# A change to a kernel

A Trainium2 kernel in raw Bass. Each change is traced through the code before it is run; then its result is given, and at the end why.

## The inputs

From the reference program:

~~~python
D_MODEL = 1024
BATCH = 1
SEQ = 2048
DEPTH = 1
HEAD_DIM = 64
MIX_WIDTH = D_MODEL
ATTN_WIDTH = MIX_WIDTH // 2
ATTN_Q_HEADS = ATTN_WIDTH // HEAD_DIM
ATTN_KV_HEADS = 2
KV_WIDTH = ATTN_KV_HEADS * HEAD_DIM
WINDOW = 128
ATTN_BLOCK = 128
RWKV_WIDTH = MIX_WIDTH // 4
RWKV_HEADS = RWKV_WIDTH // HEAD_DIM
DECAY_LORA = 64
ICLR_LORA = 64
RWKV_LN_EPS = 64e-5
GLA_VAL_WIDTH = MIX_WIDTH // 4
GLA_HEADS = 4
GLA_VAL_DIM = GLA_VAL_WIDTH // GLA_HEADS
GLA_KEY_WIDTH = GLA_VAL_WIDTH // 2
GLA_KEY_DIM = GLA_KEY_WIDTH // GLA_HEADS
GLA_GATE_LORA = 16
GLA_GATE_NORMALIZER = 16.0
GLA_CHUNK = 64
IN_SPLITS = (ATTN_WIDTH, KV_WIDTH, KV_WIDTH, ATTN_WIDTH,
             3 * RWKV_WIDTH, RWKV_WIDTH,
             GLA_KEY_WIDTH, GLA_KEY_WIDTH, GLA_VAL_WIDTH, GLA_VAL_WIDTH)
IN_WIDTH = 2 * ATTN_WIDTH + 2 * KV_WIDTH + 4 * RWKV_WIDTH + 2 * GLA_KEY_WIDTH + 2 * GLA_VAL_WIDTH
NORM_EPS = 1e-6
CHUNK = 64
Q_BLOCK = 128
EPS = 1e-6
N_HEADS_A = 8
N_KV_A = 2
N_IDX_HEADS = 8
def setup_inputs(seed=0):
    out = dict(first_inputs(seed))
    for name, value in second_inputs(seed + 1).items():
        if name != "x":
            out[name + "_2"] = value
    return out
def setup_inputs(seed=0):
    import zlib
    import numpy as np
    out = dict(_drawn_inputs(seed))
    spreads = {}
    factors = {'norm_post': 3.296,
     'attn_sinks': 8.0,
     'rwkv_mu_w': 8.0,
     'rwkv_mu_a': 2.94,
     'rwkv_w1': 3.865,
     'rwkv_w2': 3.975,
     'rwkv_a0': 6.757,
     'rwkv_k_k': 8.0,
     'rwkv_k_a': 4.717,
     'rwkv_ln_w': 5.855,
     'rwkv_ln_b': 8.0,
     'gla_gk_b': 5.833,
     'gla_norm_w': 5.874,
     'norm_g_2': 6.221,
     'merge_bias_2': 8.0,
     'q_norm_g_2': 8.0,
     'k_norm_g_2': 8.0}
    for name, (base, spread) in spreads.items():
        noise = np.random.default_rng([zlib.crc32(name.encode()), seed]).standard_normal(out[name].shape)
        drawn = base * np.exp(spread * noise) if base else spread * noise
        out[name] = __import__('jax').numpy.asarray(drawn.astype(out[name].dtype))
    for name, factor in factors.items():
        out[name] = (out[name] * factor).astype(out[name].dtype)
    return out
~~~

## The kernel

This version passes the check below. Parts that the changes do not touch are left out, as marked.

~~~python
import concourse.bass as bass
from concourse import mybir
from contextlib import ExitStack
import itertools
import numpy as np
F32 = mybir.dt.float32
I32 = mybir.dt.int32
U32 = mybir.dt.uint32
ALU = mybir.AluOpType
ACT = mybir.ActivationFunctionType
AX = mybir.AxisListType
P = 128
# ... lines 13 to 15 left out
TILES = SEQ // P
HEAD = 64
# ... lines 18 to 61 left out
def spread(ap, shape):
    return ap.broadcast_to(shape)
# ... lines 64 to 75 left out
    for which, quarter in ((0, 0.25), (1, 0.0)):
# ... lines 77 to 89 left out
def first_projections(nc, A, arena, w_rest, tables, stage1, keep, const, ahead):
    scale_ch, shift_ch = keep["scale_ch"], keep["shift_ch"]
    ident = const["ident"]
    with ExitStack() as ctx:
        sb = lambda n, s: ctx.enter_context(nc.sbuf_tensor("p1_" + n, s, F32))
        S = Signals(nc, "p1")
        B = [ctx.enter_context(nc.psum_tensor(f"p1_bank{i}", [P, 512], F32)) for i in range(8)]
# ... lines 97 to 107 left out
        flat = lambda ap: ap.rearrange("p a b -> p (a b)")
# ... lines 109 to 127 left out
        place = lambda c: moved[c] if c in moved else c + GK1 if c >= C_GQ else c
# ... lines 129 to 233 left out
                ch.link(nc.gpsimd.tensor_scalar(less, ahead["rows"][:, 1, :], -1.0, 1.0, ALU.mult, ALU.add))
# ... lines 235 to 545 left out
L_K, L_V, L_TOKV, L_SG, L_END = 0, 128, 256, 512, 768
# ... lines 547 to 549 left out
def mixers(nc, A, stage1, x1, arena, arena_loaded, x_early, keep, const, ahead, x, x1_stored):
    ident = const["ident"]
    with ExitStack() as ctx:
        sb = lambda n, s: ctx.enter_context(nc.sbuf_tensor("b1_" + n, s, F32))
        S = Signals(nc, "b1")
        banks8 = ctx.enter_context(nc.psum_tensor("b1_banks", [P, 8, 512], F32))
        RING, (ZB, XYB, STATE, OUT) = [banks8[:, i, :] for i in range(4)], [banks8[:, i, :] for i in range(4, 8)]
        rows, ahead_rows = sb("rows", [P, 3, R_W]), ahead["rows"]
# ... lines 558 to 567 left out
        late = sb("late", [P, 3, L_END])
# ... lines 569 to 572 left out
        pT = sb("pT", [P, 4, 4, P])
        am, nm, den = sb("am", [P, A_HEADS]), sb("nm", [P, A_HEADS]), sb("den", [P, A_HEADS])
# ... lines 575 to 592 left out
        flat = lambda ap: ap.rearrange("p a b -> p (a b)")
        rows_of = lambda t: slice(t * P, (t + 1) * P)
# ... lines 595 to 619 left out
        with nc.Block() as block:
# ... lines 621 to 678 left out
            def _(pool):
# ... lines 680 to 688 left out
                def key(n):
                    T = Staged(n)
# ... lines 691 to 696 left out
                def bonus_terms(n):
                    T = Staged(n)
# ... lines 699 to 702 left out
                def level_distances(n):
                    T = Staged(n)
# ... lines 705 to 729 left out
                def rwkv_terms(n):
                    T = Staged(n)
# ... lines 732 to 797 left out
            def _(pe):
# ... lines 799 to 925 left out
                def scores(n, pair_at):
                    T = Staged(n)
# ... lines 928 to 952 left out
                def gla_round(n, turn):
                    T = Staged(n)
# ... lines 955 to 958 left out
                    for l in range(4 * turn, 4 * turn + 4):
                        for h in range(G_HEADS):
                            r = slice(32 * h, 32 * h + 32)
                            keys, queries = (T.gkT[r, :], T.gqT[r, :]) if l == 0 else (gkl[r, l - 1, :], gql[r, l - 1, :])
# ... lines 963 to 968 left out
                def gla_out(n):
                    T = Staged(n)
# ... lines 971 to 979 left out
                def dense(n, piece):
                    half = piece // 4
                    if piece == 0:
                        pe.wait_ge(S["att_gated"], n + 1)
                        if n == 0:
                            pe.wait_ge(S["wout_loaded"], 16 * (KD // 2 + 1))
                    if piece % 4 == 0:
                        from_one(pe, S["r_taken"], 2 * n + half)
                    if piece == 2:
                        pe.wait_ge(S["yt1_taken"], n + 1)
                    for k in range(2 * (piece % 4), 2 * (piece % 4) + 2):
                        part = ys[:, n % 3, k * P:(k + 1) * P] if k < 4 else yT[:, k - 4, :]
                        last = mm(OUT[:, :], part, wout[:, k, half * 512:(half + 1) * 512], start=(k == 0), stop=(k == KD - 1))
                    if piece % 4 == 3:
                        last.then_inc(S["out_done"], 1)
# ... lines 995 to 1069 left out
            def _(act):
# ... lines 1071 to 1093 left out
                def level_exps(n):
                    T = Staged(n)
# ... lines 1096 to 1113 left out
                def exponentials(n, g):
                    act.wait_ge(S["max_ready"], n + 1)
                    first = 0 if n else P
# ... lines 1117 to 1120 left out
                def probabilities(n, j):
                    if j == 0:
                        act.wait_ge(S["den_ready"], n + 1)
                    first = 0 if n else P
# ... lines 1125 to 1128 left out
                def turned_probs(n, j):
                    act.wait_ge(S[f"prob{j}_done"], n + 1)
                    from_one(act, S["attT_done"], n)
                    first = 0 if n else 1
# ... lines 1133 to 1145 left out
                def gla_blocks(n):
                    act.wait_ge(S["gla1_part"], n + 1)
                    src = banks8[:, 0:4, :]
# ... lines 1149 to 1214 left out
            def _(dve):
# ... lines 1216 to 1219 left out
                def key_squares(n):
                    T = Staged(n)
# ... lines 1222 to 1250 left out
                def scaled_levels(n):
                    T = Staged(n)
# ... lines 1253 to 1257 left out
                def take_grams(n):
# ... lines 1259 to 1263 left out
                    for j in range(2):
                        dst = Gs[:, n % 2].rearrange("p k (q j) w t -> p k q j (w t)", j=2)[:, :, :, j]
# ... lines 1266 to 1302 left out
                def biased(n, pair_at):
# ... lines 1304 to 1310 left out
                    first = 0 if n else P
# ... lines 1312 to 1341 left out
                def turned_probs(n, j):
                    dve.wait_ge(S[f"prob{j}_done"], n + 1)
                    from_one(dve, S["attT_done"], n)
                    first = 0 if n else 1
                    part = lambda ap: ap[:, :, first:, :]
                    v.tensor_copy(part(pT[:, j, :, :].rearrange("p (e x) t -> p e x t", x=2)), part(bank_of(f"prob{j}", n).rearrange("p (e x t) -> p e x t", x=2, t=P))).then_inc(S[f"prob{j}_taken"], 1)
                def denominators(n):
                    dve.wait_ge(S["sink_exp"], n + 1)
                    ch.link(tt(den[:, :], den[:, :], am[:, :], ALU.add))
                    v.reciprocal(den[:, :], den[:, :]).then_inc(S["den_ready"], 1)
# ... lines 1352 to 1382 left out
                def out_sum(n):
                    dve.wait_ge(S["r_taken"], 2 * n + 2)
                    dve.wait_ge(S["out_rstd"], n + 1)
                    dve.wait_ge(S["x_loaded"], 16 * (n + 1))
                    stt(x[:, :], r[:, :], osum[:, 2:3], x[:, :], ALU.mult, ALU.add).then_inc(S["x1_ready"], 1)
# ... lines 1388 to 1456 left out
A2_HEADS, A2_KV = 8, 2
# ... lines 1458 to 1465 left out
T_QT, T_QI, T_W, T_ZA, T_BT, T_G, T_KT = 0, 512, 768, 768, 1280, 1792, 3840
# ... lines 1467 to 1476 left out
PAIRS = TILES // 2
# ... lines 1478 to 1493 left out
    return sum(len(s.units) for s in SLOTS[:j])
# ... lines 1495 to 1507 left out
def plan():
    dense = [("D", n, s / 2) for n in range(TILES) for s in range(12)] + [("D", TILES, s / 2) for s in range(0, 6, 2)]
# ... lines 1510 to 1512 left out
    order, at, pe, act, dve, done = [], 0, 0.0, 0.0, 0.0, (-1, 0)
    for step in dense:
        order.append(step)
        kind, n, s = step
        if kind == "D":
            pe, done = pe + 3.6, (n, s)
# ... lines 1519 to 1553 left out
def projections(nc, A, x1, arena, head_loaded, x_early, rest, stage, hTd, chosen, combined, KT, VC, tables, early, const, spare_rows, first_at, pr, x1_stored, gates_stored):
    ident = const["ident"]
    with ExitStack() as ctx:
        sb = lambda n, s: ctx.enter_context(nc.sbuf_tensor("p2_" + n, s, F32))
        S = Signals(nc, "p2")
        B = [ctx.enter_context(nc.psum_tensor(f"p2_bank{i}", [P, 512], F32)) for i in range(8)]
        FRONT, RING = B[0:4], B[4:8]
# ... lines 1561 to 1585 left out
        flat = lambda ap: ap.rearrange("p a b -> p (a b)")
        rows_of = lambda t: slice(t * P, (t + 1) * P)
# ... lines 1588 to 1599 left out
        with nc.Block() as block:
            @block.sync
            def _(sp):
# ... lines 1603 to 1625 left out
                def fetch_piece(e):
# ... lines 1627 to 1630 left out
                    load = lambda dst, src: sp.dma_start(dst, src).then_inc(S["piece_loaded"], 16)
# ... lines 1632 to 1763 left out
            def _(pe):
# ... lines 1765 to 1793 left out
                def turn_qk(n):
                    pe.wait_ge(S["qk_ready"], n + 1)
                    bank = bank_for("q_turn", n)
                    turned = flat(qk[:, :, :])
# ... lines 1798 to 1814 left out
                def loaded(name, n):
# ... lines 1816 to 1849 left out
                for kind, n, s in PLAN:
# ... lines 1851 to 1869 left out
                    if kind == "X":
# ... lines 1871 to 1875 left out
                        for q, head, kb in slot.units[s]:
                            at, width = blocks(slot.a)[kb]
                            rows = slice(32 * q, 32 * q + 32)
# ... lines 1879 to 1881 left out
            def _(act):
# ... lines 1883 to 1908 left out
                load = lambda dst, src: act.dma_start(dst, src).then_inc(S["early_loaded"], 16)
# ... lines 1910 to 1916 left out
                for kind, n, s in PLAN:
                    if kind == "D" and s == 0:
                        if n > 0:
                            act.wait_ge(S["zb_done"], n)
                            from_one(act, S["mix_taken"], n - 1)
                            f(flat(zb[:, :, :]), bank_of("zb", n - 1)[:, :], ACT.Silu).then_inc(S["zb_taken"], 1)
# ... lines 1923 to 1966 left out
            def _(dve):
# ... lines 1968 to 2025 left out
                def pool_u(n):
# ... lines 2027 to 2044 left out
                    tt(w1[:, :, 0:P], w2[:, :, HIST:], u[:, :, HIST:], ALU.subtract).then_inc(S["pooled_ready"], 1)
# ... lines 2046 to 2054 left out
                def index_sums(slot, m):
                    before = 4 * units_before(slot.j)
                    for q, head, kb in slot.units[m]:
# ... lines 2058 to 2064 left out
                        else:
                            dve.wait_ge(S["summed"], before + earlier[-1] + 1)
# ... lines 2067 to 2111 left out
                for kind, n, s in PLAN:
# ... lines 2113 to 2135 left out
                    if kind == "H" and SLOTS[n].b is not None:
                        if s == 0:
                            dve.wait_ge(S["act_halved"], n)
                        if s < SELECT_STEPS - 2:
                            for k in halvings(s, HALVINGS - ACT_HALVINGS, SELECT_STEPS - 2):
                                halve(SLOTS[n], ACT_HALVINGS + k)
                        elif s == SELECT_STEPS - 2:
                            candidates(SLOTS[n])
                        else:
                            select(SLOTS[n])
# ... lines 2146 to 2152 stand in the diff
def blocks_before(step):
    return sum(len(blocks(ORDER[k // PAIRS_A])) for k in range(step))
HALVES = (1, 2, 6, 7, 4, 5, 3)
# ... lines 2156 to 2192 stand in the diff
    with ExitStack() as ctx:
        sb = lambda n, s: ctx.enter_context(nc.sbuf_tensor("at_" + n, s, F32))
        S = Signals(nc, "at")
        B = [ctx.enter_context(nc.psum_tensor(f"at_bank{i}", [P, 512], F32)) for i in range(8)]
        FRONT, TURNED, OUT, SPARE = B[0:4], B[4:6], B[6], (B[7], B[2], B[3])
        qT, bias = sb("qT", [P, 2, 4, P]), sb("bias", [P, 2, SEQ])
        za, rest = sb("za", [P, 512]), sb("rest", [P, 2, T_KT - T_BT])
        s, pT = sb("s", [P, 2, 2, SEQ]), sb("pT", [P, 2, TILES, P])
        mx, nm = sb("mx", [P, 2, 4]), sb("nm", [P, 2, 8])
        den, rnum, rden = sb("den", [P, 2, 8]), sb("rnum", [P, 8]), sb("rden", [P, 8, HEAD])
        zR, aT = sb("zR", [P, 4, P]), sb("aT", [P, 2, 4, P])
        y, yb, o = sb("y", [P, 2, 2, 512]), sb("yb", [P, 2, 2, 512]), sb("o", [P, 2, D])
        T, Sy = sb("T", [P, 4, 256]), sb("Sy", [P, 4, 512])
        flat = lambda ap: ap.rearrange("p a b -> p (a b)")
        rows_of = lambda t: slice(t * P, (t + 1) * P)
        qT_of = lambda n: qT[:, n % 2, :, :] if n else first_at[:, 0:512].rearrange("p (c t) -> p c t", t=P)
# ... lines 2209 to 2215 stand in the diff
                eng.wait_ge(sem, count)
        with nc.Block() as block:
            @block.sync
            def _(sp):
                load = lambda name, dst, src: sp.dma_start(dst, src).then_inc(S[name], 16)
                def fetch_tile(n):
                    t = ORDER[n]
                    load(f"qT_loaded{n % 2}", flat(qT[:, n % 2, :, :]), stage[rows_of(t), T_QT:T_QI])
                    load(f"bias_loaded{n % 2}", bias[:, n % 2, 0:(t + 1) * P], chosen[rows_of(t), 0:(t + 1) * P])
                def fetch_za(n):
                    for g in range(A2_KV):
                        for e in range(2):
                            dst = za[64 * g:64 * g + 64, :].rearrange("p (c e t) -> p e c t", e=2, t=P)[:, e]
                            src = stage[ORDER[n] * P + 64 * e:ORDER[n] * P + 64 * e + 64, T_ZA + 256 * g:T_ZA + 256 * g + 256]
# ... lines 2230 to 2236 stand in the diff
                        load("rest_loaded", rest[:, e, :], stage[rows_of(ORDER[2 * m + e]), T_BT:T_KT])
                def fetch_x(m):
                    from_one(sp, S["out_stored"], 32 * m)
                    for e in range(2):
# ... lines 2241 to 2249 stand in the diff
                for k in range(RING_W):
# ... lines 2251 to 2271 stand in the diff
                tt = nc.gpsimd.tensor_tensor
                def halves_of_b(m):
                    pool.wait_ge(S["rest_loaded"], 32 * (m + 1))
                    if m > 0:
                        pool.wait_ge(S["spare_done"], place["a3", m - 1] + 1)
                    half = lambda e, k: rest[:, e, 256 * k:256 * k + 256]
                    moving_sums(half)
                def halves_of_a(m):
                    pool.wait_ge(S["aT_ready"], 2 * m + 2)
                    pool.wait_ge(S["spare_done"], place["b3", m] + 1)
                    half = lambda e, k: flat(aT[:, e, 2 * k:2 * k + 2, :])
                    moving_sums(half)
                def moving_sums(half):
# ... lines 2285 to 2287 left out
                    tt(T[:, 3, :], T[:, 1, :], half(0, 1), ALU.subtract).then_inc(S["T_ready"], 1)
                def stationary_sums(m):
                    pool.wait_ge(S["y_added"], 4 * m + 4)
                    from_one(pool, S["spare_done"], place["p3", m - 1] + 1 if m > 0 else 0)
                    y11, y12, y21, y22 = (y[:, e, k, :] for e in range(2) for k in range(2))
                    ch.link(tt(Sy[:, 0, :], y21, y22, ALU.add))
                    ch.link(tt(Sy[:, 1, :], Sy[:, 0, :], y11, ALU.subtract))
                    tt(Sy[:, 2, :], y11, y21, ALU.subtract)
                    tt(Sy[:, 3, :], y12, Sy[:, 1, :], ALU.subtract).then_inc(S["Sy_ready"], 1)
                WHERE = {"1": (0, 0), "2": (0, 0), "4": (0, 1), "5": (1, 1), "3": (1, 0)}
                def gated_b(name, m):
                    e, half = WHERE[name[1]]
                    pool.wait_ge(S["spare_taken"], place[name, m] + 1)
                    tt(yb[:, e, half, :], yb[:, e, half, :], gate("b", e, half), ALU.mult).then_inc(S["yb_ready"], 1)
                def gated_a(name, m):
                    e, half = WHERE[name[1]]
                    pool.wait_ge(S["spare_taken"], place[name, m] + 1)
                    pool.wait_ge(S["yb_ready"], 4 * m + 4)
# ... lines 2306 to 2312 stand in the diff
                    pool.wait_ge(S["x_loaded"], 32 * (m + 1))
                    tt(o[:, e, c], o[:, e, c], part, ALU.add).then_inc(S["o_added"], 1)
                def store(m, e, added):
# ... lines 2316 to 2343 stand in the diff
                def spare_for(name, of):
                    from_one(pe, S["spare_taken"], USES.free[name, of])
                    bank = USES.bank[name, of]
                    if bank:
                        pe.wait_ge(S["masked"], 2 * LATE_BLOCK)
                    return SPARE[bank]
                def scores(step):
                    n, c = step // PAIRS_A, step % PAIRS_A
                    if c == 0 and n > 0:
# ... lines 2353 to 2359 stand in the diff
                            last = mm(FRONT[front_of(j) + g][:, 0:w], qT_of(n)[rows, c, :], KT[rows, at:at + w], start=True, stop=True)
                        last.then_inc(S["scores"], 1)
                        yield
                def turn_probabilities(step):
                    n, c = step // PAIRS_A, step % PAIRS_A
                    nb = len(blocks(ORDER[n]))
                    for g in range(2):
                        pe.wait_ge(S["probs"], 2 * step + g + 1)
                        for kb, (at, w) in enumerate(blocks(ORDER[n])):
                            j = 2 * blocks_before(step) + g * nb + kb
# ... lines 2370 to 2372 left out
                            last.then_inc(S["turned"], 1)
                            if (g * nb + kb) % 2:
                                yield
                def values(step):
                    n, c = step // PAIRS_A, step % PAIRS_A
                    pe.wait_ge(S["pT_taken"], 2 * blocks_before(step + 1))
                    if c == 0:
                        from_one(pe, S["aT_ready"], n)
                    for kt in range(ORDER[n] + 1):
                        for g in range(2):
                            last = mm(OUT[64 * g:64 * g + 64, c * P:(c + 1) * P], VC[:, kt, 64 * g:64 * g + 64], pT[:, g, kt, :],
                                      start=(kt == 0), stop=(kt == ORDER[n]))
                    last.then_inc(S["pv_done"], 1)
                def turn_denominators(n):
                    bank = spare_for("d", n)
                    pe.wait_ge(S["rden_ready"], n + 1)
                    for c in range(PAIRS_A):
# ... lines 2390 to 2408 stand in the diff
                        pe.wait_ge(S["T_ready"], 2 * m + (1 if name[0] == "b" else 2))
                        src = T[:, {5: 0, 6: 1, 7: 2, 4: 3}[q], :]
                    src = src.rearrange("p (k t) -> p k t", t=P)
                    for b in range(4):
                        for k in range(2):
                            last = mm(bank[:, b * P:(b + 1) * P], w[:, k, b * P:(b + 1) * P], src[:, k, :], start=(k == 0), stop=(k == 1))
                        if b == 3:
                            last.then_inc(S["spare_done"], 1)
# ... lines 2417 to 2423 stand in the diff
                    else:
                        pe.wait_ge(S["Sy_ready"], m + 1)
                        src = Sy[:, {5: 0, 6: 1, 7: 2, 3: 3}[q], :]
                    src = src.rearrange("p (k t) -> p k t", t=P)
                    for k in range(4):
                        last = mm(bank[:, :], src[:, k, :], w[:, k, :], start=(k == 0), stop=(k == 3))
# ... lines 2430 to 2443 stand in the diff
                    if c == 0 and 1 <= n <= TILES:
                        turn_denominators(n - 1)
                        if step - 1 < STEPS:
                            values(step - 1)
                        for _piece in first:
                            pass
                    else:
                        for _piece in first:
                            pass
                        if 0 <= step - 1 < STEPS:
# ... lines 2454 to 2467 left out
            def _(act):
                f = nc.scalar.activation
                for step in range(STEPS):
# ... lines 2471 to 2474 left out
                    for g in range(2):
                        h = 2 * c + g
                        f(s[:, step % 2, g, 0:w], s[:, step % 2, g, 0:w], ACT.Exp, scale=-1.0, bias=nm[:, n % 2, h:h + 1], accum_out=den[:, n % 2, h:h + 1]).then_inc(S["probs"], 1)
                    from_one(act, S["pv_done"], step)
                    for g in range(2):
                        for kb, (at, wide) in enumerate(blocks(tile)):
                            j = 2 * blocks_before(step) + g * nb + kb
                            act.wait_ge(S["turned"], j + 1)
                            f(flat(pT[:, g, at // P:(at + wide) // P, :]), TURNED[j % 2][:, 0:wide], ACT.Copy).then_inc(S["pT_taken"], 1)
            @block.vector
            def _(dve):
                v = nc.vector
                tt = v.tensor_tensor
                def mask(step, part):
# ... lines 2489 to 2502 left out
                    if part == 1:
                        dve.wait_ge(S["masked"], 2 * blocks_before(step + 1))
# ... lines 2505 to 2509 left out
                def join_heads(n):
                    dve.wait_ge(S["spare_done"], place["d", n] + 1)
                    dve.wait_ge(S["za_loaded"], 64 * (n + 1))
                    tt(flat(zR[:, :, :]), SPARE[USES.bank["d", n]][:, :], za[:, :], ALU.mult).then_inc(S["spare_taken"], 1)
                    dve.wait_ge(S["spare_taken"], place["d", n] + 1)
                    dve.wait_ge(S["pv_done"], PAIRS_A * (n + 1))
                    if n >= 2:
                        dve.wait_ge(S["spare_done"], place["a3", n // 2 - 1] + 1 if n % 2 else max(place["a1", n // 2 - 1], place["a2", n // 2 - 1]) + 1)
                        dve.wait_ge(S["T_ready"], 2 * (n // 2 - 1) + 2)
                    tt(flat(aT[:, n % 2, :, :]), OUT[:, :], flat(zR[:, :, :]), ALU.mult).then_inc(S["aT_ready"], 1)
                    dve.wait_ge(S["aT_ready"], n + 1)
                def take(name, m):
                    kind, q = name[0], int(name[1])
                    to = y if kind == "a" else yb
                    c11, c21, c12, c22 = to[:, 0, 0, :], to[:, 0, 1, :], to[:, 1, 0, :], to[:, 1, 1, :]
                    p1 = c12 if place[kind + "2", m] < place[kind + "6", m] else c11
                    u3 = c22 if place[kind + "4", m] < place[kind + "5", m] else c21
                    bank = SPARE[USES.bank[name, m]][:, :]
                    dve.wait_ge(S["spare_done"], place[name, m] + 1)
                    dve.wait_ge(S["spare_taken"], place[name, m])
                    if q == 1:
                        if kind == "b":
                            from_one(dve, S["o_added"], 4 * m)
                        if kind == "p":
                            dve.wait_ge(S["y_added"], 4 * m + 4)
                        last = v.tensor_copy(p1, bank)
                    elif q == 2:
# ... lines 2537 to 2544 stand in the diff
                        tt(c22, bank, u3, ALU.add)
                        last = tt(c12, bank, c12, ALU.add)
# ... lines 2547 to 2571 stand in the diff
        sb = lambda n, s: ctx.enter_context(nc.sbuf_tensor(n, s, F32))
        dram = lambda n, s: nc.dram_tensor(n, s, F32, kind="Internal").ap()
        const = dict(ident=sb("ident", [P, P]), g_ch=sb("g_ch", [P, KD]))
        keep = dict(scale_ch=sb("scale_ch", [P, KD]), shift_ch=sb("shift_ch", [P, KD]), gate_row=dram("gate_row", (P, D)))
        stage1 = dram("stage1", (SEQ, M_END))
        x1, stage = dram("x1", (SEQ, D)), dram("stage", (SEQ, T_KT))
        hTd, chosen, combined = dram("hTd", (SEQ, D)), dram("chosen", (SEQ, SEQ)), dram("combined", (P, COMBINED))
        identity_loaded = nc.alloc_semaphore("identity_loaded")
# ... lines 2580 to 2585 left out
        with nc.sbuf_tensor("tables", [P, TILES, 2, ROT + IDX_ROT], F32) as tables, ExitStack() as mixing:
            ahead = {name: mixing.enter_context(nc.sbuf_tensor("ahead_" + name, shape, F32)) for name, shape in (("rows", [P, 3, R_W]), ("sums", [P, P]), ("chunk_of", [P, 2]))}
            arena = mixing.enter_context(nc.sbuf_tensor("arena", [P, HEAD_COLUMNS + A_HEADS * 2 * P], F32))
            with nc.sbuf_tensor("w_in_rest", [P, KD - W_HEAD, IN1 + GK1], F32) as w_rest:
# ... lines 2590 to 2594 left out
            with ExitStack() as second:
# ... lines 2596 to 2598 left out
                with ExitStack() as projecting:
                    rest = projecting.enter_context(nc.sbuf_tensor("w_in_2_rest", [P, KD, C2_GATES - C2_ZA], F32))
# ... lines 2601 to 2607 left out
        half = 1 << level
# ... lines 2609 to 2649 left out
    A, fed = {}, {}
    for name, a in arrays.items():
        fed["in_" + name] = a
        A[name] = nc.dram_tensor("in_" + name, a.shape, mybir.dt.from_np(a.dtype), kind="ExternalInput").ap()
# ... lines 2654 to 2656 left out
~~~

## The check

Each version is built for the chip and then run in the instruction-level simulator with its race detector on. The run must end, and the outputs must be finite and agree with the reference within bounds. A version can fail by a data race, a semaphore race, a deadlock, NaN or inf, wrong values, a read of memory that it has not written, or a refusal by the build. The simulator fills memory that was never written with NaN and refuses most reads of bytes that still belong to an earlier tile. The race detector takes semaphore waits and drains, with what follows from them, as order. Queue order serves between TensorE's matmuls and transposes, except in the row-tile case below; on another engine it does not order a compute instruction's write after an earlier compute instruction's read, whatever the distance. It also counts as data races, when nothing orders them, two engines on one PSUM bank and 32-partition quadrant, reads included; two matmuls from different row tiles of one tiling mode into one bank and quadrant; and two Pool instructions in which different Q7 cores both read or both write the same 16 partitions, the cores being counted from each operand's start partition. A wait on an engine's compute instruction covers its earlier compute instructions. Most reads of SBUF or PSUM bytes last written under another tensor's name are refused, padding included.

## Change 1, to the kernel above

~~~diff
--- before.py
+++ after.py
@@ -2146,7 +2146,7 @@
                     if kind == "H" and n == 0 and s == 0:
                         whole_tiles()
         S.close()
-ORDER = (2, 4, 6, 8, 10, 12, 14, 15, 13, 11, 9, 7, 5, 3, 1, 0)
+ORDER = (4, 15, 1, 14, 3, 12, 2, 11, 5, 10, 6, 9, 7, 8, 13, 0)
 PAIRS_A = A2_HEADS // A2_KV
 STEPS = PAIRS_A * TILES
 BLOCKS_OF = 2 * PAIRS_A
@@ -2156,37 +2156,49 @@
 HALF_W, SLOT_W, RING_W = 1024, 2048, 5
 SLOTS_W = 14
 COMBINED = SLOTS_W * SLOT_W
-LATE_PAIR = PAIRS - 1
-DENSE_EARLY = (("b1", "b2", "b6"), ("b7", "b4", "b5"), ("b3", "a1", "a2"), ("a6", "a7", "a4"), ("a5", "a3", "p1"), ("p2", "p6"), ("p7", "p4"), ("p5", "p3"))
-DENSE_LATE = (("b1", "b6", "b7"), ("b2", "b5", "b4"), ("b3", "a1", "a6"), ("a7", "a2", "a5"), ("a4", "a3", "p1"), ("p2", "p6"), ("p7", "p5"), ("p4", "p3"))
-LATE_BANK = {"d": 0, "1": 0, "2": 0, "6": 1, "7": 2, "5": 1, "4": 2, "3": 1}
+LAST = PAIRS - 1
+FIRST_DENSE = ((), (), (), ("b1", "b2"), ("b6", "b7"), ("b4", "b5"), ("b3",), ())
+DENSE = (("a1", "a2"), ("a6", "a7", "a4"), ("a5", "a3", "p1"), ("p2", "p4"), ("p6", "p7"), ("p5", "p3"), ("b1", "b2", "b6", "b7"), ("b4", "b5", "b3"))
+LAST_DENSE = (("a1", "a2", "a6"), ("a7", "a4", "a5", "a3"), ("p1", "p2", "p4"), ("p6", "p7", "p5", "p3"), ("B00", "B01"), ("A00", "A01"), ("B10", "B11"), ("P00", "P01"))
+END_DENSE = ("A10", "A11", "P10", "P11")
+LATE_STEP = STEPS - PAIRS_A
 def dense_of(step):
     m = step // BLOCKS_OF
-    if m < 1:
-        return ()
-    return (DENSE_LATE if m >= LATE_PAIR else DENSE_EARLY)[step % BLOCKS_OF]
+    if m > LAST:
+        return tuple((name, LAST) for name in END_DENSE)
+    names = (FIRST_DENSE if m == 0 else LAST_DENSE if m == LAST else DENSE)[step % BLOCKS_OF]
+    return tuple((name, m - 1 if name[0] in "ap" else m) for name in names)
 def slot_of(name):
     half = HALVES.index(int(name[1])) + (7 if name[0] == "a" else 0)
     return (7 + HALVES.index(int(name[1])), 0) if name[0] == "p" else (half // 2, half % 2)
 class Uses:
     def __init__(self):
         self.place, self.bank, self.free = {}, {}, {}
-        self.last_of_slot, self.y_place = {}, {}
-        last = {}
-        for step in range(STEPS + BLOCKS_OF):
-            late = step >= BLOCKS_OF * LATE_PAIR
-            n, m = step // PAIRS_A, step // BLOCKS_OF - 1
-            names = ([("d", n - 1)] if step % PAIRS_A == 0 and 1 <= n <= TILES else []) + [(name, m) for name in dense_of(step)]
+        self.loads, self.loads_of, self.last_of_load, self.loaded = [], {}, [], []
+        self.y_place = {}
+        last, in_buffer, rotated = {}, [0] * RING_W, 0
+        for step in range(STEPS + 1):
+            n = step // PAIRS_A
+            names = ([("d", n - 1)] if step % PAIRS_A == 0 and n >= 1 else []) + list(dense_of(step))
             for name, of in names:
                 k = len(self.place)
                 self.place[name, of] = k
-                bank = LATE_BANK[name[-1]] if late else 0
+                bank = rotated % 3
+                rotated += step >= LATE_STEP
                 self.bank[name, of], self.free[name, of] = bank, last.get(bank, 0)
                 last[bank] = k + 1
-                if name != "d":
-                    self.last_of_slot[SLOTS_W * of + slot_of(name)[0]] = k + 1
-                if name in ("a2", "a4", "a5", "a3"):
-                    self.y_place[name, of] = 4 * of + sum((e, of) in self.y_place for e in ("a2", "a4", "a5", "a3")) + 1
+                keys = [] if name[0] in "dP" else [(name[0], 0), (name[0], 1)] if name[0] in "AB" else [(of, slot_of(name)[0])]
+                for key in keys:
+                    if key not in self.loads:
+                        buffer = len(self.loads) % RING_W
+                        in_buffer[buffer] += 32 if key[0] == "A" else 16
+                        self.loads.append(key)
+                        self.loaded.append(in_buffer[buffer])
+                        self.last_of_load.append(0)
+                    self.last_of_load[self.loads.index(key)] = k + 1
+                self.loads_of[name, of] = [self.loads.index(key) for key in keys]
+                if name in ("a2", "a4", "a5", "a3") or name[0] == "A":
+                    self.y_place[name, of] = len(self.y_place) + 1
 USES = Uses()
 def attention(nc, A, x1, stage, chosen, combined, out, KT, VC, ring, const, first_at, gates_stored):
     ident = const["ident"]
@@ -2209,7 +2221,8 @@
         bias_of = lambda n: bias[:, n % 2, :] if n else first_at[:, 512:]
         gate = lambda kind, e, half: rest[:, e, (512 if kind == "a" else 1536) + 512 * half:(1024 if kind == "a" else 2048) + 512 * half]
         place, y_place = USES.place, USES.y_place
-        LATE_BLOCK = blocks_before(BLOCKS_OF * LATE_PAIR)
+        LATE_BLOCK = blocks_before(LATE_STEP)
+        end_wo = lambda h, k: s[:, h, k // 3, P + 512 * (k % 3):P + 512 * (k % 3) + 512] if k < 6 else flat(pT[:, h, 4 * k - 23:4 * k - 19, :])
         front_of = lambda j: 2 * (j % 2) if j < LATE_BLOCK else 0
         def from_one(eng, sem, count):
             if count > 0:
@@ -2230,7 +2243,7 @@
                             load("za_loaded", dst, src.rearrange("p (c t) -> p c t", t=P))
                 def fetch_rest(m):
                     from_one(sp, S["y_added"], 4 * m)
-                    if ORDER[2 * m] == TILES - 2:
+                    if max(ORDER[2 * m:2 * m + 2]) >= TILES - 2:
                         for b in range(2):
                             sp.wait_ge(gates_stored[b], 32 * PAIRS * GATE_CHUNKS // 4)
                     for e in range(2):
@@ -2241,9 +2254,25 @@
                         load("x_loaded", o[:, e, :], x1[rows_of(ORDER[2 * m + e]), :])
                 def fetch_weights(k):
                     if k >= RING_W:
-                        sp.wait_ge(S["spare_done"], USES.last_of_slot[k - RING_W])
-                    at = k % SLOTS_W * SLOT_W
-                    load(f"w_loaded{k % RING_W}", ring[:, k % RING_W, :], combined[:, at:at + SLOT_W])
+                        sp.wait_ge(S["spare_done"], USES.last_of_load[k - RING_W])
+                    of, slot = USES.loads[k]
+                    dst, loaded = ring[:, k % RING_W, :], f"w_loaded{k % RING_W}"
+                    if of == "B":
+                        load(loaded, dst.rearrange("p (c n) -> p c n", c=2), A["w_branch_b_2"][0][256 * slot:256 * slot + 256, :].rearrange("(c p) n -> p c n", p=P))
+                    elif of == "A":
+                        for g in range(A2_KV):
+                            r = 256 * g + 2 * HEAD * slot
+                            load(loaded, dst[HEAD * g:HEAD * g + HEAD, :].rearrange("p (c n) -> p c n", c=2), A["w_branch_a_2"][0][r:r + 2 * HEAD, :].rearrange("(c p) n -> p c n", p=HEAD))
+                    else:
+                        load(loaded, dst, combined[:, SLOT_W * slot:SLOT_W * slot + SLOT_W])
+                def fetch_end_wo():
+                    sp.wait_ge(S["turned"], 2 * blocks_before(LATE_STEP))
+                    sp.wait_ge(S["pv_done"], LATE_STEP)
+                    for h in range(2):
+                        rows = lambda k, w: A["w_out_2"][0][k * P:(k + w) * P, 512 * h:512 * h + 512].rearrange("(k p) n -> p k n", p=P)
+                        for k in (0, 3):
+                            load(f"wo_loaded{h}", s[:, h, k // 3, P:P + 3 * 512].rearrange("p (k n) -> p k n", k=3), rows(k, 3))
+                        load(f"wo_loaded{h}", flat(pT[:, h, 1:9, :]).rearrange("p (k n) -> p k n", k=2), rows(6, 2))
                 fetch_tile(1)
                 fetch_za(0)
                 fetch_rest(0)
@@ -2251,21 +2280,31 @@
                     fetch_weights(k)
                 fetch_x(0)
                 fetched = RING_W
-                for step in range(STEPS + BLOCKS_OF):
+                for step in range(STEPS + 1):
                     n, c = step // PAIRS_A, step % PAIRS_A
+                    m, at = step // BLOCKS_OF, step % BLOCKS_OF
                     if c == 0 and 1 <= n and n + 1 < TILES:
                         sp.wait_ge(S["masked"], 2 * blocks_before(PAIRS_A * n))
                         fetch_tile(n + 1)
                     if c == 1 and 1 <= n < TILES:
                         sp.wait_ge(S["spare_taken"], place["d", n - 1] + 1)
                         fetch_za(n)
-                    if step % BLOCKS_OF == 2 and 2 <= step // BLOCKS_OF <= PAIRS:
-                        fetch_x(step // BLOCKS_OF - 1)
-                    if step % BLOCKS_OF == 5 and 1 <= step // BLOCKS_OF < PAIRS:
-                        fetch_rest(step // BLOCKS_OF)
-                    while fetched < SLOTS_W * PAIRS and step >= BLOCKS_OF and USES.last_of_slot[fetched - RING_W] <= max(place[name, step // BLOCKS_OF - 1] for name in dense_of(step)) + 1:
+                    if at == (3 if m < LAST else 2) and 1 <= m <= LAST:
+                        fetch_rest(m)
+                    if at == (6 if m < LAST else 5) and 1 <= m <= LAST:
+                        fetch_x(m)
+                    if step == LATE_STEP + 1:
+                        fetch_end_wo()
+                    done = max([0] + [place[use] + 1 for use in dense_of(step)])
+                    while fetched < len(USES.loads) and USES.last_of_load[fetched - RING_W] <= done:
                         fetch_weights(fetched)
                         fetched += 1
+                for e in range(2):
+                    for h in range(2):
+                        sp.wait_ge(S["spare_taken"], place[f"P{e}{h}", LAST] + 1)
+                        sp.dma_start(out[rows_of(ORDER[2 * LAST + e]), 512 * h:512 * h + 512], o[:, e, 512 * h:512 * h + 512]).then_inc(S["end_stored"], 16)
+                sp.wait_ge(S["out_stored"], 32 * LAST)
+                sp.wait_ge(S["end_stored"], 64)
             @block.gpsimd
             def _(pool):
                 ch = Chain(pool, S["pool_step"])
@@ -2306,7 +2345,7 @@
                     ch.link(tt(y[:, e, half, :], y[:, e, half, :], gate("a", e, half), ALU.mult))
                     tt(y[:, e, half, :], y[:, e, half, :], yb[:, e, half, :], ALU.add).then_inc(S["y_added"], 1)
                 def out_sum(name, m):
-                    e, half = {"p2": (0, 0), "p4": (1, 0), "p5": (1, 1), "p3": (0, 1)}[name]
+                    e, half = {"p2": (0, 0), "p7": (1, 0), "p5": (1, 1), "p3": (0, 1)}[name]
                     part = yb[:, half, e, :]
                     c = slice(512 * half, 512 * half + 512)
                     pool.wait_ge(S["spare_taken"], place[name, m] + 1)
@@ -2316,28 +2355,24 @@
                     pool.wait_ge(S["o_added"], added)
                     pool.dma_start(out[rows_of(ORDER[2 * m + e]), :], o[:, e, :]).then_inc(S["out_stored"], 16)
                 halves_of_b(0)
-                for m in range(PAIRS):
-                    late = m + 1 >= LATE_PAIR
-                    dense = DENSE_LATE if late else DENSE_EARLY
-                    for step_names in dense:
-                        for name in step_names:
-                            if name in ("b2", "b4", "b5", "b3"):
-                                gated_b(name, m)
-                            if name == "b3":
-                                halves_of_a(m)
-                            if name in ("a2", "a4", "a5", "a3"):
-                                gated_a(name, m)
-                            if name == "a3":
-                                stationary_sums(m)
-                            if name == "p3" and m + 1 < PAIRS:
-                                halves_of_b(m + 1)
-                            if name in ("p2", "p4", "p5", "p3"):
-                                out_sum(name, m)
-                            if name == ("p4" if late else "p5"):
-                                store(m, 1, 4 * m + 3)
-                            if name == "p3":
-                                store(m, 0, 4 * m + 4)
-                pool.wait_ge(S["out_stored"], 16 * TILES)
+                for step in range(STEPS):
+                    for name, m in dense_of(step):
+                        if name in ("b2", "b4", "b5", "b3"):
+                            gated_b(name, m)
+                        if name == "a1":
+                            halves_of_a(m)
+                        if name in ("a2", "a4", "a5", "a3"):
+                            gated_a(name, m)
+                        if name == "a3":
+                            stationary_sums(m)
+                        if name in ("p2", "p7", "p5", "p3"):
+                            out_sum(name, m)
+                        if name == "p7" and m + 1 < LAST:
+                            halves_of_b(m + 1)
+                        if name == "p5":
+                            store(m, 1, 4 * m + 3)
+                        if name == "p3":
+                            store(m, 0, 4 * m + 4)
             @block.tensor
             def _(pe):
                 mm, tr = nc.tensor.matmul, nc.tensor.transpose
@@ -2353,7 +2388,7 @@
                         pe.wait_ge(S[f"qT_loaded{n % 2}"], 16 * ((n + 1) // 2))
                     for kb, (at, w) in enumerate(blocks(ORDER[n])):
                         j = blocks_before(step) + kb
-                        before = j - 2 if j <= LATE_BLOCK else j - 1
+                        before = j - 2 if j < LATE_BLOCK + (LATE_BLOCK % 2 == 0) else j - 1
                         for g in range(2):
                             from_one(pe, S["masked"], 2 * before + g + 1)
                             rows = slice(64 * g, 64 * g + 64)
@@ -2390,19 +2425,21 @@
                         last = tr(bank[:, c * P:(c + 1) * P], flat(rden[:, 2 * c:2 * c + 2, :]), ident[:, :])
                     last.then_inc(S["spare_done"], 1)
                 def weights_of(name, m):
-                    slot, half = slot_of(name)
-                    k = SLOTS_W * m + slot
-                    pe.wait_ge(S[f"w_loaded{k % RING_W}"], 16 * (k // RING_W + 1))
-                    return ring[:, k % RING_W, half * HALF_W:] if name[0] != "p" else ring[:, k % RING_W, :]
+                    for k in USES.loads_of[name, m]:
+                        pe.wait_ge(S[f"w_loaded{k % RING_W}"], USES.loaded[k])
+                    return [ring[:, k % RING_W, :] for k in USES.loads_of[name, m]]
+                def halves_of_weights(name, m):
+                    w, half = weights_of(name, m)[0], slot_of(name)[1]
+                    return w if name[0] == "p" else w[:, half * HALF_W:half * HALF_W + HALF_W]
                 def branch(name, m):
                     q = int(name[1])
-                    bank, w = spare_for(name, m), weights_of(name, m)[:, 0:HALF_W].rearrange("p (k n) -> p k n", k=2)
+                    bank, w = spare_for(name, m), halves_of_weights(name, m).rearrange("p (k n) -> p k n", k=2)
                     if q in (1, 2, 3):
                         if name[0] == "b":
                             pe.wait_ge(S["rest_loaded"], 32 * (m + 1))
                             half = lambda e, k: rest[:, e, 256 * k:256 * k + 256]
                         else:
-                            pe.wait_ge(S["aT_ready"], 2 * m + 2)
+                            pe.wait_ge(S["aT_ready"], 2 * m + (2 if q == 3 else 1))
                             half = lambda e, k: flat(aT[:, e, 2 * k:2 * k + 2, :])
                         src = half(*{1: (0, 0), 2: (0, 1), 3: (1, 1)}[q])
                     else:
@@ -2417,7 +2454,7 @@
                         yield
                 def project(name, m):
                     q = int(name[1])
-                    bank, w = spare_for(name, m), weights_of(name, m).rearrange("p (k n) -> p k n", k=4)
+                    bank, w = spare_for(name, m), halves_of_weights(name, m).rearrange("p (k n) -> p k n", k=4)
                     if q in (1, 2, 4):
                         pe.wait_ge(S["y_added"], y_place[{1: "a2", 2: "a4", 4: "a5"}[q], m])
                         src = {1: y[:, 0, 0, :], 2: y[:, 0, 1, :], 4: y[:, 1, 1, :]}[q]
@@ -2430,14 +2467,41 @@
                         if k == 3:
                             last.then_inc(S["spare_done"], 1)
                         yield
-                def dense(step, names):
-                    for name in names:
-                        yield from (project if name[0] == "p" else branch)(name, step // BLOCKS_OF - 1)
-                for step in range(-1, STEPS + BLOCKS_OF):
+                def plain_branch(name, m):
+                    e, h = int(name[1]), int(name[2])
+                    bank, w = spare_for(name, m), weights_of(name, m)
+                    if name[0] == "B":
+                        pe.wait_ge(S["rest_loaded"], 32 * (m + 1))
+                        src = rest[:, e, 0:512].rearrange("p (k t) -> p k t", t=P)
+                    else:
+                        pe.wait_ge(S["aT_ready"], 2 * m + e + 1)
+                        src = aT[:, e, :, :]
+                    for b in range(4):
+                        for k in range(4):
+                            at = 1024 * (k % 2) + 512 * h + b * P
+                            last = mm(bank[:, b * P:(b + 1) * P], w[k // 2][:, at:at + P], src[:, k, :], start=(k == 0), stop=(k == 3))
+                        if b == 3:
+                            last.then_inc(S["spare_done"], 1)
+                        yield
+                def plain_project(name, m):
+                    e, h = int(name[1]), int(name[2])
+                    bank = spare_for(name, m)
+                    pe.wait_ge(S[f"wo_loaded{h}"], 48)
+                    for k in range(8):
+                        pe.wait_ge(S["y_added"], USES.y_place[f"A{e}{k // 4}", m])
+                        last = mm(bank[:, :], y[:, e, k // 4, k % 4 * P:k % 4 * P + P], end_wo(h, k), start=(k == 0), stop=(k == 7))
+                        if k == 7:
+                            last.then_inc(S["spare_done"], 1)
+                        if k % 2:
+                            yield
+                def dense(names):
+                    for name, m in names:
+                        yield from {"p": project, "P": plain_project, "A": plain_branch, "B": plain_branch}.get(name[0], branch)(name, m)
+                for step in range(-1, STEPS + 1):
                     n, c = step // PAIRS_A, step % PAIRS_A
                     pieces = scores(step + 1) if step + 1 < STEPS else iter(())
-                    names = dense_of(step)
-                    first, others = dense(step, names[:1]), dense(step, names[1:])
+                    names = dense_of(step) if step >= 0 else ()
+                    first, others = dense(names[:1]), dense(names[1:])
                     left = 4 * len(names[1:])
                     next(pieces, None)
                     next(pieces, None)
@@ -2537,8 +2601,14 @@
                         last = tt(c11, bank, p1, ALU.add)
                     elif q == 6:
                         last = tt(c12, bank, p1, ALU.add)
+                    elif q == 7 and kind == "p":
+                        tt(u3, bank, c12, ALU.add).then_inc(S["u3"], 1)
+                        dve.wait_ge(S["u3"], m + 1)
+                        last = tt(c21, u3, c21, ALU.subtract)
                     elif q == 7:
                         last = tt(u3, bank, c12, ALU.add)
+                    elif q == 4 and kind == "p":
+                        last = v.tensor_copy(c21, bank)
                     elif q == 4:
                         last = tt(c21, u3, bank, ALU.subtract)
                     elif q == 5:
@@ -2547,25 +2617,42 @@
                     else:
                         last = tt(c12, bank, c12, ALU.add)
                     last.then_inc(S["spare_taken"], 1)
-                for step in range(-1, STEPS + BLOCKS_OF):
+                def take_plain(name, m):
+                    kind, e, h = name[0], int(name[1]), int(name[2])
+                    bank = SPARE[USES.bank[name, m]][:, :]
+                    dve.wait_ge(S["spare_done"], place[name, m] + 1)
+                    if kind == "B":
+                        dve.wait_ge(S["o_added"], 4 * m)
+                        tt(yb[:, e, h, :], bank, gate("b", e, h), ALU.mult).then_inc(S["spare_taken"], 1)
+                    elif kind == "A":
+                        tt(y[:, e, h, :], bank, gate("a", e, h), ALU.mult).then_inc(S["spare_taken"], 1)
+                        dve.wait_ge(S["spare_taken"], place[name, m] + 1)
+                        tt(y[:, e, h, :], y[:, e, h, :], yb[:, e, h, :], ALU.add).then_inc(S["y_added"], 1)
+                    else:
+                        c = slice(512 * h, 512 * h + 512)
+                        dve.wait_ge(S["x_loaded"], 32 * (m + 1))
+                        tt(o[:, e, c], bank, o[:, e, c], ALU.add).then_inc(S["spare_taken"], 1)
+                def take_all(names):
+                    for name, m in names:
+                        (take_plain if name[0] in "ABP" else take)(name, m)
+                def denominators(n):
+                    dve.wait_ge(S["probs"], 2 * PAIRS_A * (n + 1))
+                    v.reciprocal(rnum[:, :], den[:, n % 2, :]).then_inc(S["rden_small"], 1)
+                    dve.wait_ge(S["rden_small"], n + 1)
+                    v.tensor_copy(rden[:, :, :], spread(rnum[:, :].unsqueeze(2), [P, 8, HEAD])).then_inc(S["rden_ready"], 1)
+                for step in range(-1, STEPS + 1):
                     n, c = step // PAIRS_A, step % PAIRS_A
-                    names, m = dense_of(step), step // BLOCKS_OF - 1
-                    turning = c == 0 and 1 <= n <= TILES
-                    if turning:
-                        dve.wait_ge(S["probs"], 2 * step)
-                        v.reciprocal(rnum[:, :], den[:, (n - 1) % 2, :]).then_inc(S["rden_small"], 1)
-                        dve.wait_ge(S["rden_small"], n)
-                        v.tensor_copy(rden[:, :, :], spread(rnum[:, :].unsqueeze(2), [P, 8, HEAD])).then_inc(S["rden_ready"], 1)
+                    names = dense_of(step) if step >= 0 else ()
                     if step + 1 < STEPS:
                         mask(step + 1, 0)
-                    if turning:
+                    if c == 0 and n >= 1:
                         join_heads(n - 1)
-                    for name in names[:1]:
-                        take(name, m)
+                    take_all(names[:1])
                     if step + 1 < STEPS:
                         mask(step + 1, 1)
-                    for name in names[1:]:
-                        take(name, m)
+                    if c == PAIRS_A - 1 and step >= 0:
+                        denominators(n)
+                    take_all(names[1:])
         S.close()
 def build(nc, A, out):
     with ExitStack() as ctx:
~~~

### Trace

1. Hunks in order.
 - ORDER is permuted: first tile 4, second 15, last pair (13, 0).
 - The step tables are rewritten. `a` and `p` of pair m-1 and `b` of pair m now share pair m's steps; pair 7 uses plain products B, A, P. `Uses` lists ring loads, and its banks rotate from step 60.
 - `end_wo` places w_out_2 in spare columns of `s` and `pT`; `fetch_rest`'s gate condition changes.
 - SP: loads by key, `fetch_end_wo`, final stores on `end_stored`.
 - Pool: loop by step, `p7` for `p4`, final wait removed.
 - PE: `before` changed, list-valued weights, `aT_ready` relaxed, plain generators added.
 - DVE: `p4`/`p7` reordered, semaphore `u3`, `take_plain`, `denominators` one step earlier.

2. ORDER. `fetch_tile(1)` now reads tile 15 at once. In the earlier version tile 15 was fetched at step 24 and `fetch_rest(3)` came at step 29, so no gate wait preceded that fetch either; the order for `chosen` must come from before this block. Gates of tiles 14 and 15 are read in pairs 1 and 0, and both satisfy `max(...) >= TILES - 2`, so SP waits for both `gates_stored` totals. `first_at` must hold tile 4's queries and 640 bias columns instead of 384. Its allocation and filling are left out, so no fault can be drawn from it.

3. Do weight loads arrive in order? Pairs 0..6 have 14 keys each: b1/b2, b6/b7, b4/b5, b3/a1, a2/a6, a7/a4, a5/a3, then seven p. That is 98, plus B0, B1, A0, A1: 102. Load 5 reuses buffer 0 after b2. Load 8 (p2) waits for a1, the last use of load 3, which precedes p2. Load 98 (B0) waits for load 93 (p4), 101 for load 96 (p5), all at steps 58 and 59. An A load makes two DMAs and `in_buffer` adds 32, so PE's `USES.loaded[k]` is the full count. A refill follows `spare_done` of the last use, which follows PE's wait on the previous load.

4. Can SP block ahead of a load? `fetch_rest(m)` at index 3 needs y_added 4m; a3 of m-1 is at index 2. For pair 7 it is index 2, with a3 at index 1 (28). `fetch_x(m)` at index 6 needs out_stored 32m; p5 and p3 are at index 5. Pair 7: index 5 against index 3. Both counts awaited here come from an earlier step.

5. T. Pool order is halves_of_b(0), halves_of_a(0), halves_of_b(1), and so on, giving T_ready 1, 2, 3, matching PE's 2m+1 and 2m+2. halves_of_b(m+1), at p7 of m, waits for a3 of m; halves_of_a(m) waits for b3 of m and aT_ready 2m+2, which join_heads(2m+1) supplies before that step's dense takes. The last halves_of_b call is halves_of_b(6); pair 7 needs none.

6. aT. a1 and a2 read e=0 only, so 2m+1 is enough; a3 reads e=1 and waits 2m+2. join_heads(2m+2), four steps later, waits for a1, a2 and T_ready 2m+2; the odd tile waits for a3. These cover the PE and Pool readers.

7. y and yb. b1 of m waits o_added 4m, supplied by p of m-1. p1 waits y_added 4m+4, after gated_a has read yb. a1 writes y after DVE has seen `spare_done` of all earlier p, which includes the Sy users, so Pool's reads of y are done too. `spare_taken` increments stay in place order, since `d` comes first, then names[:1], then names[1:].

8. The new p algebra. Order p1, p2, p4, p6, p7, p5, p3. M1 goes to c12; c11 = M2+M1; c21 = M4; c12 = M6+M1; c22 = M7+c12; after `u3` reaches m+1, c21 = c22-M4; then c22 and c12 gain M5, and c12 gains M3. The former result c21 = u3-M4 is kept. out_sum maps p7 to (1, 0), so e=1 is complete after p7 and p5 at count 4m+3; the store of e=0 follows at 4m+4.

9. denominators(n) at step 4n+3 waits 8(n+1) probs. Those need masks issued at DVE step 4n+2 and ACT's copies of the preceding step; the latter need PE only through step 4n+2. No circle arises. Does rewriting rnum or rden race? join_heads(n) waited for `d` on PE, which had waited `rden_ready`, and it stands three steps before the next denominators. ACT's reuse of den two tiles later follows later masks.

10. Banks. Step 60: d14 on B7, B00 on B2, B01 on B3. Nonzero banks wait masked 2*LATE_BLOCK, so DVE's last score reads from B2/B3 are over. Later uses cycle: A00 B7, A01 B2, B10 B3, B11 B7, P00 B2, P01 B3, d15 B7, A10 B2, A11 B3, P10 B7, P11 B2; `free` names each bank's last take. LATE_BLOCK is a multiple of 4, hence even; block LATE uses FRONT 0 last held by LATE-2, and the new `before` gives j-2 up to that j, then j-1.

11. Plain products. B weights: channel 128k+p, loaded as rows 256*slot + 128c + p, agrees with rest's k blocks. A weights: partition 64g+d, column block 2*slot+c, row 256g+128*slot+64c+d, agrees with `fetch_za`'s (c e) layout. Each gives [channel, token] as before, and y block k is channel 128k+p against w_out row 128k+p. Whether the combined weights carry another factor is left out. Every width is 128 or 512 fp32, legal in one bank.

12. y_added. The seven Strassen pairs give 28 from Pool; p1 of pair 6 made DVE wait 28 before DVE's A00 adds 29. PE's waits are 29..32. Two engines increment, but in an established order. take_plain waits `spare_taken` between its product and its sum, and that also covers the yb written by B.

13. `s` and `pT` reuse. `fetch_end_wo` waits turned 2*LATE_BLOCK and pv_done 60, so PE has read all of steps 0..59; ACT and DVE writes precede those. Steps 60..63 are tile 0: columns 0:128 of s and block 0 of pT. The DMAs write columns 128..1663 and blocks 1..8, disjoint. Values(59) runs at PE step 60, so SP at 61 is not stuck. Three DMAs per h reach 48, PE's wait.

14. End. fetch_x(7) precedes P's x_loaded 256. SP stores each half after `spare_taken` of its P, then waits 224 and 64; both totals agree (7 pairs × 32, 4 × 16). Pool's lost final wait is replaced there.

15. No printed line fails. The riskiest new access is the w_out_2 load into live `s` and `pT`; `sp.wait_ge(S["pv_done"], LATE_STEP)` with the `turned` wait closes it. The open risk is the unprinted `first_at` for a larger first tile. The forecast is a pass.

Verdict before the run: it passes the check (chance of passing: 75 in 100).

### Result

The version passed the check. It also gave the right result on a Trainium2 chip.

## Why change 1 passed

A near version failed with a semaphore race:

~~~text
SemaphoreRace: PE (I-30380) waits for semaphore $125 at_wo_loaded >= 48, which can be met by SP (I-24912) (incremented it to 16), SP (I-24913) (incremented it to 32), SP (I-24914) (incremented it to 48) and also by SP (I-24915) (incremented it to 64), SP (I-24916) (incremented it to 80), SP (I-24917) (incremented it to 96): on hardware the wait may pass after either.
~~~

From that version to this one (the hunks that bear on the fault; 5 others are left out):

~~~diff
--- before.py
+++ after.py
@@ -2272,6 +2272,6 @@
                         rows = lambda k, w: A["w_out_2"][0][k * P:(k + w) * P, 512 * h:512 * h + 512].rearrange("(k p) n -> p k n", p=P)
                         for k in (0, 3):
-                            load("wo_loaded", s[:, h, k // 3, P:P + 3 * 512].rearrange("p (k n) -> p k n", k=3), rows(k, 3))
-                        load("wo_loaded", flat(pT[:, h, 1:9, :]).rearrange("p (k n) -> p k n", k=2), rows(6, 2))
+                            load(f"wo_loaded{h}", s[:, h, k // 3, P:P + 3 * 512].rearrange("p (k n) -> p k n", k=3), rows(k, 3))
+                        load(f"wo_loaded{h}", flat(pT[:, h, 1:9, :]).rearrange("p (k n) -> p k n", k=2), rows(6, 2))
                 fetch_tile(1)
                 fetch_za(0)
@@ -2486,5 +2487,5 @@
                     e, h = int(name[1]), int(name[2])
                     bank = spare_for(name, m)
-                    pe.wait_ge(S["wo_loaded"], 48 * (h + 1))
+                    pe.wait_ge(S[f"wo_loaded{h}"], 48)
                     for k in range(8):
                         pe.wait_ge(S["y_added"], USES.y_place[f"A{e}{k // 4}", m])
~~~

The easiest place to break is the load of `w_out_2` for the last pair. `fetch_end_wo` starts six DMAs: three for h = 0, then three for h = 1, with no wait between them. `plain_project` for P00 needs only the first three.

In the near version all six incremented one semaphore, `wo_loaded`, in steps of 16 to a total of 96. PE waited for `48 * (h + 1)`. The message names that fault: the wait for 48 "can be met by" the increments to 16, 32 and 48 "and also by" those to 64, 80 and 96. The h = 1 loads could fill the count while h = 0 data was missing.

The passing version uses `load(f"wo_loaded{h}", ...)` and `pe.wait_ge(S[f"wo_loaded{h}"], 48)`. Each semaphore receives exactly three increments of 16, so 48 is its whole total and can mean only that all three loads finished.

The deciding rule is in the message, and the Trainium skill's DMA page agrees: DMAs from one issuing engine need not complete in order, and DMAs in flight on one semaphore can fill each other's counts. By that page the near version could have fed PE stale weights on a chip; that was not run.

The trace in hindsight. The forecast was right. Step 13 decided it with "Three DMAs per h reach 48, PE's wait", which is the whole total of each semaphore. It did not say why one semaphore for both halves would fail, and step 15 named another risk, the reuse of live `s` and `pT`. The doubt over `first_at` for a larger first tile, and the order for `chosen` in step 2, rested on left-out lines; the pass settles both for this build.

To carry over. When a change adds several DMAs in flight from one queue and a consumer waits for only some of them, check that every increment of its semaphore which the wait does not count is ordered after the wait or after the increments that the wait counts.
